# A change to a kernel

A Trainium2 kernel in raw Bass. Each change is traced through the code before it is run; then its result is given, and at the end why.

## The inputs

From the reference program:

~~~python
D_MODEL = 1024
BATCH = 1
SEQ = 256
DEPTH = 2
N_EVEN = (DEPTH + 1) // 2
N_ODD = DEPTH // 2
D_PLE = 256
D_FF = 2816
EPS = 1e-6
N_NORMS = 5
NEG_BIG = -1e30
F_MIN = 1e-6
LB_MAX = 0.999
A_HEADS = 8
A_HEAD_DIM = 64
A_WIDTH = A_HEADS * A_HEAD_DIM
A_CHUNK = 128
B_HEADS = 4
B_KEY_DIM = 128
B_VAL_DIM = 128
B_KW = B_HEADS * B_KEY_DIM
B_VW = B_HEADS * B_VAL_DIM
B_CHUNK = 64
EVEN_IN = 2 * A_WIDTH + 2 * B_KW + 2 * B_VW
EVEN_OUT = A_WIDTH + B_VW
C_HEADS = 8
C_NOPE = 128
C_ROPE = 64
C_V = 128
C_QK = C_NOPE + C_ROPE
Q_LORA = 384
KV_LORA = 256
ODD_IN = Q_LORA + KV_LORA + C_ROPE
ATTN_BLOCK = 128
ROPE_THETA = 10000.0
ATTN_SCALE = C_QK ** -0.5
DEPTH_2 = 1
ATTN_HEADS = 6
ATTN_HEAD_DIM = 64
ATTN_WIDTH = ATTN_HEADS * ATTN_HEAD_DIM
MOBA_BLOCK = 256
MOBA_TOPK = 3
MOBA_QUERY_CHUNK = 64
SSD_HEADS = 6
SSD_HEAD_DIM = 64
SSD_WIDTH = SSD_HEADS * SSD_HEAD_DIM
SSD_GROUPS = 2
SSD_STATE = 128
SSD_CONV = 4
SSD_CHUNK = 128
XBC_WIDTH = SSD_WIDTH + 2 * SSD_GROUPS * SSD_STATE
def setup_inputs(seed=0):
    out = dict(first_inputs(seed))
    for name, value in second_inputs(seed + 1).items():
        if name != "x":
            out[name + "_2"] = value
    return out
def setup_inputs(seed=0):
    import zlib
    import numpy as np
    out = dict(_drawn_inputs(seed))
    spreads = {}
    factors = {'gmlp_v_norm': 8.0,
     'gmlp_b_s': 8.0,
     'hgrn_out_norm': 8.0,
     'mla_q_a_norm': 8.0,
     'mla_kv_a_norm': 8.0,
     'mla_q_norm': 8.0,
     'mla_k_norm': 8.0,
     'conv_b_2': 7.12,
     'd_skip_2': 23.657,
     'ssd_norm_2': 15.111,
     'norm_ffn_2': 2.918,
     'norm_mix_2': 3.086,
     'dt_bias_2': 2.812,
     'a_log_2': 3.428,
     'pool_scale_2': 8.0}
    for name, (base, spread) in spreads.items():
        noise = np.random.default_rng([zlib.crc32(name.encode()), seed]).standard_normal(out[name].shape)
        drawn = base * np.exp(spread * noise) if base else spread * noise
        out[name] = __import__('jax').numpy.asarray(drawn.astype(out[name].dtype))
    for name, factor in factors.items():
        out[name] = (out[name] * factor).astype(out[name].dtype)
    return out
~~~

## The kernel

This version passes the check below. Parts that the changes do not touch are left out, as marked.

~~~python
import math
from contextlib import ExitStack
import concourse.bass as bass
from concourse import mybir
class Steps:
    def __init__(self, sem, names, calls=1):
        self.sem, self.names, self.calls, self.said = sem, names, calls, 0
    def after(self, name, call=0):
        return call * len(self.names) + self.names.index(name) + 1
    def done(self, instruction, name, call=0):
        self.said += 1
        assert self.said == self.after(name, call), (name, self.names[(self.said - 1) % len(self.names)])
        instruction.then_inc(self.sem, 1)
def build_block(nc, io, out):
    f32, f32r, i32 = mybir.dt.float32, mybir.dt.float32r, mybir.dt.int32
    ALU, ACT, AX = mybir.AluOpType, mybir.ActivationFunctionType, mybir.AxisListType
    P = 128
    T, D = io["x"].shape[1:]
    TT = T // P
    KT = D // P
    FF = io["ffn_w_gate"].shape[3]
    HC = 256
    NCH = FF // HC
    EPS = 1e-6
    assert T == 256 and D == 1024 and FF % HC == 0
    SLOT = 2048
    RING = 3
    FFN_SLOTS = 3 * NCH
# ... lines 29 to 31 left out
    for name in PLAN:
        base.append(total)
# ... lines 34 to 37 left out
    for name in PLAN:
        call_base.append([])
        bank_base.append([])
        for c, n in enumerate(FEATURES_OF[name]):
            call_base[-1].append(calls_so_far)
            bank_base[-1].append(banks_so_far)
# ... lines 44 to 48 left out
    with ExitStack() as stack:
        def sb(name, shape, dt=f32):
            return stack.enter_context(nc.sbuf_tensor(name, shape, dt))
        def sem(name):
            return stack.enter_context(nc.semaphore(name))
        SPARE = 10240
        SUM1, SUM2, SUM3, HIGH1, HIGH2, HIGH3 = (1536 + SLOT * i for i in range(6))
        MIX = 1536 + 6 * SLOT
# ... lines 57 to 62 stand in the diff
        x = sb("x_rows", [P, TT, D])
        xn = sb("xn", [P, TT, D])
# ... lines 65 to 68 left out
        prod_h = sb("prod_h", [P, 2, T], f32r)
        prod_l = sb("prod_l", [P, 2, T], f32r)
# ... lines 71 to 77 left out
        ones = sb("ones", [P, P])
        mean_sq = sb("mean_sq", [P, TT])
        rstd = sb("rstd", [P, TT])
        minus_half = sb("minus_half", [P, 16])
# ... lines 82 to 90 stand in the diff
        ssd_gain = sb("ssd_gain", [P, 384])
        pool_gain = sb("pool_gain", [P, 256])
# ... lines 93 to 102 left out
        arena = sb("arena", [P, 20552])
        ps = stack.enter_context(nc.psum_tensor("ps", [P, 8, 512], f32))
        def bank(b, w=512):
            return ps[:, b, 0:w]
# ... lines 107 to 112 left out
        weights_used = sem("weights_used")
# ... lines 114 to 120 left out
        cols_ready = sem("cols_ready")
# ... lines 122 to 127 left out
        turned = sem("turned")
# ... lines 129 to 134 left out
        prod_ready = sem("prod_ready")
        prod_turned = sem("prod_turned")
        blocks_ready = sem("blocks_ready")
        blocks_out = sem("blocks_out")
        blocks_moved = sem("blocks_moved")
        prod_high = sem("prod_high")
        prod_low = sem("prod_low")
# ... lines 142 to 144 left out
        sum_loaded = [sem(f"sum_loaded{j}") for j in range(2)]
        sum_ready, sum_high, sum_low = sem("sum_ready"), sem("sum_high"), sem("sum_low")
# ... lines 147 to 153 stand in the diff
            def __init__(self, s):
                self.sem, self.n = s, 0
# ... lines 156 to 159 left out
        act_link, dve_link, pool_link = Chain(act_chain), Chain(dve_chain), Chain(pool_chain)
# ... lines 161 to 171 left out
        for s, name in enumerate(PLAN):
# ... lines 173 to 176 left out
            if name == "hybrid":
                for j in range(2):
# ... lines 179 to 194 stand in the diff
        summed = [base[s] + PLACE["sum", g] for s, name in enumerate(PLAN) if name == "ffn" for g in PAIRS]
        spare = {base[s] + u: u for s in range(1, len(PLAN)) if PLAN[s - 1] == "ple" for u in range(2)}
# ... lines 197 to 202 left out
        def split_high(act, n):
# ... lines 204 to 209 left out
            if n in summed:
                act.wait_ge(last_sum_ready, summed.index(n) + 1)
# ... lines 212 to 217 left out
        def split_low(dve, n):
            if n < 2:
                for j, (ready, done) in enumerate(((first_high, first_low), (high_ready, split_ready))):
                    dve.wait_ge(ready, n + 1)
                    nc.vector.tensor_tensor(first_part(wl, n, j), first_part(raw, n, j), first_part(wh, n, j).bitcast(f32),
                                            ALU.subtract).then_inc(done, 1)
                return
            dve.wait_ge(high_ready, n + 1)
            nc.vector.tensor_tensor(low_of(n)[:, 0:width[n]], raw[:, n % RING, 0:width[n]],
                                    high_of(n)[:, 0:width[n]].bitcast(f32), ALU.subtract)\
              .then_inc(split_ready, 1)
        class Ahead:
            def __init__(self, split):
                self.split, self.n = split, 0
            def through(self, eng, n):
                while self.n <= min(n, total - 1):
                    self.split(eng, self.n)
                    self.n += 1
            def before(self, eng, n):
                self.through(eng, n + RING - 1)
        act_ahead, dve_ahead = Ahead(split_high), Ahead(split_low)
# ... lines 239 to 263 left out
        def project_out(pe, s, c, n, by_halves=True, rest=None, order=(0, 1, 2, 3)):
            for j in range(4):
# ... lines 266 to 270 left out
                for i, (kk, half, tt) in enumerate(pieces):
# ... lines 272 to 276 left out
                    if j == 1 and i == 3 and rest is not None:
                        rest()
                m.then_inc(weights_used, 1)
        def load_square(sp, n, w, order=(0, 1, 2, 3)):
            v = w.rearrange("(k p) n -> p k n", p=P)
            for s, b in enumerate(order):
# ... lines 283 to 289 left out
        def rows_product(pe, n, outs, first_of=None, halfway=None, after_k=None):
            for half in range(2):
                take_slot(pe, n + half)
                for kk in range(4):
                    if first_of is not None and kk % 2 == 0:
# ... lines 295 to 298 left out
                    if after_k is not None:
                        after_k(4 * half + kk)
                if half == 0 and halfway is not None:
                    halfway()
        def columns_product(pe, n, outs, w, first_of=None, halfway=None):
            for half in range(2):
                take_slot(pe, n + half)
                for kk in range(4):
                    if first_of is not None and kk % 2 == 0:
                        turned_by(pe, first_of, 0, 2 * half + kk // 2 + 1)
                    for j, o in enumerate(outs):
                        m = by_columns(o, 4 * half + kk, n + half, kk, w, j * P, half + kk == 0, half + kk == 4)
                m.then_inc(weights_used, 1)
                if half == 0 and halfway is not None:
# ... lines 313 to 403 left out
        def half_tile_dve(dve, s, tt, u, gain):
# ... lines 405 to 408 left out
            for k in range(4 * u, 4 * u + 4):
                m = nc.vector.scalar_tensor_tensor(out=htl[:, k, tt * P:(tt + 1) * P], in0=ps[:, 2 * tt + u, (k % 4) * P:(k % 4 + 1) * P],
                                                   scalar=cols[:, gain + k:gain + k + 1], in1=hth[:, k, tt * P:(tt + 1) * P].bitcast(f32),
                                                   op0=ALU.mult, op1=ALU.subtract)
            m.then_inc(cols_low, 1)
        def norm_act(act, s, gain, banks=(0, 1, 2, 3)):
# ... lines 415 to 420 left out
            elif PLAN[s] == "hybrid":
# ... lines 422 to 424 left out
            elif gain is not None:
# ... lines 426 to 452 left out
        def norm_dve(dve, s, gain, banks=(0, 1, 2, 3)):
# ... lines 454 to 459 left out
            elif PLAN[s] == "hybrid":
# ... lines 461 to 477 left out
        def rms_row_pe(pe, r, b):
            pe.wait_ge(r_steps, 3 * r + 1)
            for tt in range(TT):
                m = nc.tensor.matmul(ps[:, b, tt * P:(tt + 1) * P], ones[:, :], r_diag[:, tt, :], start=True, stop=True)
# ... lines 482 to 500 left out
        def ffn_load(sp, n, f, w_gate, w_up, w_down):
# ... lines 502 to 507 left out
            def down(slot, k0):
                v = raw_view(slot, 2, D)
                return [(v[:, j:j + 1, :], d[:, k0 + j:k0 + j + 1, :]) for j in range(2)]
            def load_far(sp, q, c):
                if q > 0:
                    sp.wait_ge(sums_used, 3 * q)
                for half, at in ((0, SUM1), (1, SUM3)):
                    v = arena[:, at:at + SLOT].rearrange("p (k n) -> p k n", k=4)
# ... lines 516 to 518 left out
            for i, (kind, c) in enumerate(ORDER):
                j = n + i
                if kind in ("a", "b"):
                    pieces = gate_up(raw_view(j, 4, 2 * HC), "ab".index(kind), c * HC)
                elif kind == "d":
                    pieces = down(j, 2 * c)
                elif kind == "b11":
                    pieces = gate_up(raw_view(j, 4, 2 * HC), 0, c * HC)
                elif kind == "b21":
                    pieces = gate_up(raw_view(j, 4, 2 * HC), 1, c * HC)
                elif kind == "b22":
# ... lines 530 to 534 left out
                elif kind != "sum":
                    if j == 2:
                        sp.wait_ge(raw_loaded[0], 32)
                    load_slot(sp, j, pieces)
                for q, g in enumerate(PAIRS):
# ... lines 540 to 546 stand in the diff
            return (1, 2) if c - 2 in PAIRS else (0, 1)
        def far(c):
            return c - 1 in PAIRS
        def mixed(j):
            return arena[:, MIX + 512 * j:MIX + 512 * (j + 1)].rearrange("p (k t) -> p k t", k=4)
        near_1, far_1 = (xn[:, t, 512:1024] for t in range(2))
        far_0 = arena[:, FAR_ROWS:FAR_ROWS + 2 * HC]
        diag = arena[:, R_DIAG:R_DIAG + TT * P].rearrange("p (t n) -> p t n", t=TT)
        def product_rows(c, tt):
            if far(c):
                return (far_0, far_1)[tt]
            if c in PAIRS:
                return (bank(0), near_1)[tt]
            return bank(gate_banks(c)[tt])
        def row_scale(c, tt):
            return 1.0 if far(c) or (c in PAIRS and tt == 1) else rstd[:, tt:tt + 1]
# ... lines 563 to 569 stand in the diff
            def gate_up(place, k, banks=(0, 1)):
                m = by_rows([bank(b) for b in banks], k, place, k % 4, 2 * HC, k == 0, k == KT - 1)
                if k % 4 == 3:
                    m.then_inc(weights_used, 1)
            def down(c, halfway=None):
                first, last, place = c == 0, c == NCH - 1, n + PLACE["d", c]
                h, l = (last_h, last_l) if last else product_home(c)
                pe.wait_ge(prod_low, f * NCH + TURN.index(c) + 1)
                take_slot(pe, place)
                pieces = [(kk, tt, half) for kk in range(2) for tt in range(TT) for half in range(2)]
                if last:
                    pieces.sort(key=lambda v: (v[1], v[2]) if s == FINAL else v[2])
                for i, (kk, tt, half) in enumerate(pieces):
                    at = kk * D + half * 512
                    m = product(bank(4 + 2 * tt + half), h[:, tt, kk * P:(kk + 1) * P], l[:, tt, kk * P:(kk + 1) * P],
                                wh[:, place % RING, at:at + 512], wl[:, place % RING, at:at + 512],
                                first and kk == 0, last and kk == 1)
                    if last and s == FINAL and i in (3, 5):
                        m.then_inc(final_ready, 1)
                    elif last and i == 3:
                        m.then_inc(half_ready, 1)
                    if halfway is not None and i == 3:
                        halfway()
                m.then_inc(weights_used, 1)
            def turn_product(b=2):
                for tt in range(TT):
                    for kk in range(2):
                        at = tt * HC + kk * P
                        m = nc.tensor.transpose(ps[:, b, at:at + P], prod[:, tt, kk * P:(kk + 1) * P], ident[:, :])
                m.then_inc(prod_turned, 1)
# ... lines 600 to 603 left out
            def first_by_features(pe):
# ... lines 605 to 626 left out
                for b in range(4):
# ... lines 628 to 631 left out
                    elif b in (0, 2) or s == 0:
# ... lines 633 to 639 left out
            def first_by_tiles(pe):
                for tt in range(TT):
# ... lines 642 to 653 left out
                            m.then_inc(weights_used, 1)
                    if tt == 0:
# ... lines 656 to 673 stand in the diff
                    w = slice(kk * 512, (kk + 1) * 512)
                    m = product(bank(b), rows_h(kk), rows_l(kk), w_h[:, w], w_l[:, w], first and kk == 0, last and kk == 3, not first)
# ... lines 676 to 682 left out
            def of_slot(kind, c):
                p = n + PLACE[kind, c]
                take_slot(pe, p)
                return wh[:, p % RING, :], wl[:, p % RING, :]
            def of_sum(high, low):
                return arena_r[:, high:high + SLOT], arena_r[:, low:low + SLOT]
# ... lines 689 to 694 stand in the diff
                pe.wait_ge(prod_ready, f * NCH + TURN.index(c - 1) + 1)
                quarter(0, *near[0], *of_slot("b11", c), True, True).then_inc(weights_used, 1)
# ... lines 697 to 699 left out
                quarter(0, *near[1], *of_slot("b21", c), False, True).then_inc(weights_used, 1)
                pe.wait_ge(sum_low, 3 * q + 3)
# ... lines 702 to 732 stand in the diff
                if s + 1 in ple_of:
# ... lines 734 to 745 stand in the diff
                for tt in tiles or product_tiles(c):
                    if far(c):
                        act.wait_ge(combined, 5 * pair_of(c - 1) + (4, 3)[tt])
                    elif c in PAIRS:
                        act.wait_ge(prod_ready, f * NCH + TURN.index(c))
                        if tt == 1:
                            act.wait_ge(combined, 5 * pair_of(c) + 5)
                    else:
                        act.wait_ge(weights_used, n + PLACE["b", c] + 1)
                    nc.scalar.activation(silu_g[:, tt, :], product_rows(c, tt)[:, 0:HC], ACT.Silu, scale=row_scale(c, tt)).then_inc(silu_ready, 1)
# ... lines 756 to 780 stand in the diff
                act.wait_ge(mix_ready, f + 1)
                nc.scalar.activation(arena_r[:, MIX_HIGH:MIX_HIGH + 4 * 512], arena[:, MIX:MIX + 4 * 512], ACT.Copy)
                v = arena_r[:, MIX_HIGH + 4 * 512:MIX_HIGH + 5 * 512].rearrange("p (k t) -> p k t", k=4)
                nc.scalar.activation(v, rows_turned[:, 4:KT, P:T], ACT.Copy).then_inc(mix_high, 1)
            def sum_high_of(c, j, high, at):
                act.wait_ge(sum_ready, 3 * pair_of(c) + j)
                nc.scalar.activation(arena_r[:, high:high + SLOT], arena[:, at:at + SLOT], ACT.Copy).then_inc(sum_high, 1)
            def evict(c, j):
                if j == 0:
                    act.wait_ge(weights_used, n + PLACE["b11", c] + 1)
# ... lines 791 to 794 left out
            def through(kind, c):
                act_ahead.through(act, n + PLACE[kind, c])
# ... lines 797 to 803 left out
            if s == 0:
                act.wait_ge(cols_turned, 2)
                nc.scalar.activation(cols[:, MIX2:ROWS_A], ps[:, 5, MIX2:ROWS_A], ACT.Copy).then_inc(cols_ready, 1)
                nc.scalar.activation(conv_cols[:, :], ps[:, 5, P:P + ROWS_B], ACT.Copy).then_inc(cols_ready, 1)
# ... lines 808 to 874 stand in the diff
            def multiply(c):
                for i, tt in enumerate(product_tiles(c)):
                    dve.wait_ge(silu_ready, TT * (f * NCH + TURN.index(c)) + i + 1)
                    m = nc.vector.scalar_tensor_tensor(out=prod[:, tt, :], in0=product_rows(c, tt)[:, HC:2 * HC], scalar=row_scale(c, tt),
                                                       in1=silu_g[:, tt, :], op0=ALU.mult, op1=ALU.mult)
# ... lines 880 to 893 stand in the diff
                                        high[:, :, :].bitcast(f32), ALU.subtract).then_inc(prod_low, 1)
            def pair_of(c):
                return len(PAIRS) * f + PAIRS.index(c)
            def row_diagonals():
                rms(dve, s)
                for tt in range(TT):
                    m = nc.vector.tensor_scalar(diag[:, tt, :], ident[:, :], rstd[:, tt:tt + 1], None, ALU.mult)
                m.then_inc(mix_diag, 1)
            def turned_rows():
                dve_link(dve, nc.vector.tensor_tensor(rows_turned, hth[:, :, :].bitcast(f32), htl[:, :, :].bitcast(f32), ALU.add))
# ... lines 904 to 910 stand in the diff
                dve_link(dve, nc.vector.tensor_tensor(mixed(1), mixed(0), a11, ALU.subtract))
                nc.vector.tensor_tensor(mixed(3), mixed(1), a12, ALU.add).then_inc(mix_ready, 1)
            def mix_low_parts():
                dve.wait_ge(mix_high, f + 1)
                nc.vector.tensor_tensor(arena_r[:, MIX:MIX + 4 * 512], arena[:, MIX:MIX + 4 * 512],
                                        arena_r[:, MIX_HIGH:MIX_HIGH + 4 * 512].bitcast(f32), ALU.subtract)
                at = MIX_HIGH + 4 * 512
                nc.vector.tensor_tensor(arena_r[:, MIX + 4 * 512:MIX + 5 * 512].rearrange("p (k t) -> p k t", k=4), rows_turned[:, 4:KT, P:T],
                                        arena_r[:, at:at + 512].bitcast(f32).rearrange("p (k t) -> p k t", k=4), ALU.subtract).then_inc(mix_low, 1)
            def raw_of(kind, c):
                p = n + PLACE[kind, c]
                dve.wait_ge(raw_loaded[p % RING], 32 * loads_through(p))
                return raw[:, p % RING, :]
            def sum_of(at):
                return arena[:, at:at + SLOT]
            def far_sum(c):
                q = pair_of(c)
                for loaded in sum_loaded:
                    dve.wait_ge(loaded, 32 * (q + 1))
                nc.vector.tensor_tensor(sum_of(SUM3), sum_of(SUM3), sum_of(SUM1), ALU.add).then_inc(sum_ready, 1)
            def near_sums(c):
                q = pair_of(c)
                w = raw_of("b11", c)
                dve.wait_ge(sum_ready, 3 * q + 1)
                dve.wait_ge(mix_low, f + 1)
                nc.vector.tensor_tensor(sum_of(SUM1), sum_of(SUM1), w, ALU.add).then_inc(sum_ready, 1)
                nc.vector.tensor_tensor(sum_of(SUM2), sum_of(SUM3), w, ALU.add).then_inc(sum_ready, 1)
            def last_sum(c):
                p = n + PLACE["sum", c]
                dve.wait_ge(split_ready, p - RING + 1)
                dve.wait_ge(sum_ready, 3 * pair_of(c) + 3)
                nc.vector.tensor_tensor(raw[:, p % RING, :], sum_of(SUM2), raw_of("b21", c), ALU.add).then_inc(last_sum_ready, 1)
            def sum_low_of(c, j, high, at):
                dve.wait_ge(sum_high, 3 * pair_of(c) + j)
                if j == 1:
                    dve.wait_ge(sum_ready, 3 * pair_of(c) + 3)
                if j == 3:
                    dve.wait_ge(last_sum_ready, pair_of(c) + 1)
                nc.vector.tensor_tensor(arena_r[:, at:at + SLOT], arena[:, at:at + SLOT], arena_r[:, high:high + SLOT].bitcast(f32),
                                        ALU.subtract).then_inc(sum_low, 1)
            def combine(c, j):
                q = 5 * pair_of(c)
                if j == 0:
                    dve.wait_ge(evicted, 2 * pair_of(c) + 2)
                    m = nc.vector.tensor_tensor(far_1, far_1, bank(3), ALU.subtract)
                elif j == 1:
                    dve.wait_ge(sums_used, 3 * pair_of(c) + 3)
                    m = nc.vector.tensor_tensor(near_1, near_1, bank(1), ALU.add)
                elif j == 2:
                    dve.wait_ge(combined, q + 2)
                    m = nc.vector.tensor_tensor(far_1, far_1, near_1, ALU.subtract)
                elif j == 3:
                    dve.wait_ge(weights_used, n + PLACE["b22", c] + 1)
                    m = nc.vector.tensor_tensor(far_0, bank(2), near_1, ALU.subtract)
                else:
                    dve.wait_ge(weights_used, n + PLACE["sum", c] + 1)
                    m = nc.vector.tensor_tensor(near_1, near_1, bank(3), ALU.add)
                m.then_inc(combined, 1)
            def through(kind, c):
                dve_ahead.through(dve, n + PLACE[kind, c])
# ... lines 971 to 976 left out
            if s == 0:
                dve.wait_ge(cols_ready, 3)
                nc.vector.tensor_tensor(lb[:, 0, :], cols[:, LB:LB + 4], cols[:, LB:LB + 4], ALU.subtract).then_inc(lb_steps, 1)
            multiply(0)
            row_diagonals()
            if s == 0:
                dve.wait_ge(lb_steps, 2)
                dve_link(dve, nc.vector.reciprocal(lb[:, 2, :], lb[:, 1, :]))
                dve_link(dve, nc.vector.tensor_tensor(lb[:, 2, :], lb[:, 2, :], lb[:, 1, :], ALU.mult))
# ... lines 986 to 1007 stand in the diff
                    combine(c, 2)
                    combine(c, 3)
                    multiply(c + 1)
# ... lines 1011 to 1053 stand in the diff
                turn_dve(dve, s + 1, 0, 2, dst=p_low, dst_h=p_high, banks=(3,))
            if s != FINAL:
                add_result(dve, s, 0.5 if f < 4 else 1.0)
        rows_turned = arena[:, SUM2:SUM2 + KT * T].rearrange("p (k t) -> p k t", k=KT)
# ... lines 1058 to 1060 left out
        last_h, last_l = hth[:, KT - 2:KT, :], htl[:, KT - 2:KT, :]
# ... lines 1062 to 1068 left out
        final_sq = arena[:, 1536:1536 + TT * D].rearrange("p (t n) -> p t n", t=TT)
        last_sq = arena[:, 4096:4097]
# ... lines 1071 to 1077 left out
        p_rows = arena[:, 0:TT * HC].rearrange("p (t n) -> p t n", t=TT)
        ple_sq = arena[:, 1536:1536 + TT * D].rearrange("p (t n) -> p t n", t=TT)
        gained = arena[:, 5120:5120 + TT * D].rearrange("p (t n) -> p t n", t=TT)
        ple_ms = arena[:, 4096:4096 + 2 * TT]
        ple_warm = arena[:, 4104:4105]
        ple_rs = arena[:, 4100:4100 + TT]
        gain_row = arena[:, 512:512 + D]
# ... lines 1085 to 1095 left out
        def ple_pe(pe, s, l):
# ... lines 1097 to 1101 left out
            for tt in range(TT):
                for kk in range(2):
                    for half in range(2):
                        c = kk * D + half * 512
                        m = product(bank(2 * tt + half), p_high[:, kk, tt * P:(tt + 1) * P], p_low[:, kk, tt * P:(tt + 1) * P],
# ... lines 1107 to 1123 left out
            for tt in range(TT):
                for j in (2, 3):
# ... lines 1126 to 1129 left out
                    for i, (kk, half) in enumerate(pieces):
# ... lines 1131 to 1145 left out
        def ple_act(act, s, l):
# ... lines 1147 to 1151 left out
            nc.scalar.activation(ple_warm, ones[:, 0:1], ACT.Sigmoid)
# ... lines 1153 to 1239 left out
        def repeated(v, axis, n):
            v = v.unsqueeze(axis)
            return v.broadcast_to([n if i == axis else d for i, d in enumerate(v.shape)])
# ... lines 1243 to 2435 left out
        def hybrid_act(act, s):
# ... lines 2437 to 2486 left out
            def row_high(j):
                act.wait_ge(HA_PE.sem, HA_PE.after(f"rows_turned{j}"))
# ... lines 2489 to 2529 left out
        def hybrid_dve(dve, s):
# ... lines 2531 to 2629 left out
            def low(k, n_k, src):
                return nc.vector.tensor_tensor(htl[:, k:k + n_k, :].rearrange("p k t -> p (k t)"), src,
                                               hth[:, k:k + n_k, :].bitcast(f32).rearrange("p k t -> p (k t)"), ALU.subtract)
# ... lines 2633 to 2712 left out
        def load_rows(q, which):
            for dst, at, v in which:
                q.dma_start(dst[at:at + v.shape[0], :], v).then_inc(gains_rows_loaded if v is PARAM_ROWS[0][2] else rows_loaded, 16)
# ... lines 2716 to 2742 left out
        def final_act(act):
            for tt, o, at, name in ((0, slice(0, D), mean_sq[:, 0:1], "0"), (1, slice(0, HD), mean_sq[:, 1:2], "1a"),
                                    (1, slice(HD, D), last_sq, "1b")):
                act.wait_ge(FIN_DVE.sem, FIN_DVE.after("sum" + name))
# ... lines 2747 to 2784 left out
        def _(pool):
# ... lines 2786 to 2792 left out
            nc.gpsimd.memset(ones[:, :], 1.0).then_inc(consts_ready, 1)
# ... lines 2794 to 2807 left out
        def _(act):
            load_rows(act, PARAM_ROWS)
            act.wait_ge(cols_turned, 1)
            nc.scalar.activation(cols[:, 0:MIX2], ps[:, 7, 0:MIX2], ACT.Copy).then_inc(cols_ready, 1)
            act.wait_ge(cols_ready, 1)
# ... lines 2813 to 2829 left out
        def _(dve):
            dve.wait_ge(cols_ready, 1)
# ... lines 2832 to 2883 left out
~~~

## The check

Each version is built for the chip and then run in the instruction-level simulator with its race detector on. The run must end, and the outputs must be finite and agree with the reference within bounds. A version can fail by a data race, a semaphore race, a deadlock, NaN or inf, wrong values, a read of memory that it has not written, or a refusal by the build. The simulator fills memory that was never written with NaN and refuses most reads of bytes that still belong to an earlier tile.

## Change 1, to the kernel above

~~~diff
--- before.py
+++ after.py
@@ -57,6 +57,7 @@
         MIX_HIGH = MIX + 5 * 4 * P
         FAR_ROWS = MIX_HIGH + 5 * 4 * P
         R_DIAG = FAR_ROWS + 2 * HC
+        MOVED = R_DIAG + TT * P
         raw = sb("raw", [P, RING, SLOT])
         wh = sb("wh", [P, RING, SLOT], f32r)
         wl = sb("wl", [P, RING, SLOT], f32r)
@@ -82,9 +83,8 @@
         p_high = sb("p_high", [P, 2, T], f32r)
         p_low = sb("p_low", [P, 2, T], f32r)
         prod_blocks = xn[:, 0, 0:512]
-        bounce = nc.dram_tensor("bounce", [P, 512], f32).ap()
+        bounce = [nc.dram_tensor(f"bounce{j}", [P, 512], f32).ap() for j in range(2)]
         prod_moved = xn[:, 1, 0:512]
-        moved_tiles = prod_moved.rearrange("p (q g t) -> p g q t", q=4, g=4)
         vnorm = sb("vnorm", [P, 512])
         onorm = sb("onorm", [P, 128])
         qk_norm = sb("qk_norm", [P, 2, 64])
@@ -147,7 +147,7 @@
         last_sum_ready = sem("last_sum_ready")
         sums_used = sem("sums_used")
         mix_diag, mix_row, mix_ready = sem("mix_diag"), sem("mix_row"), sem("mix_ready")
-        mix_high, mix_low = sem("mix_high"), sem("mix_low")
+        mix_taken, mix_high, mix_low = sem("mix_taken"), sem("mix_high"), sem("mix_low")
         evicted, combined = sem("evicted"), sem("combined")
         act_chain, dve_chain, pool_chain = sem("act_chain"), sem("dve_chain"), sem("pool_chain")
         class Chain:
@@ -179,16 +179,18 @@
                     width[base[s] + 2 + j] = 4 * 384
                     width[base[s] + 4 + j] = 4 * 262
         PAIRS = (5,)
-        ORDER = [("a", 0), ("b", 0), ("a", 1), ("b", 1), ("d", 0)]
-        waiting, c = [1], 2
-        while c < NCH - 1:
+        ORDER, waiting, c = [], [], 0
+        while c < NCH:
             if c in PAIRS:
                 ORDER += [("b11", c), ("b21", c), ("b22", c), ("d", waiting.pop(0)), ("sum", c)]
-                waiting, c = [c + 1, c], c + 2
+                waiting, c = waiting + [c + 1, c], c + 2
             else:
-                ORDER += [("a", c), ("b", c)] + [("d", w) for w in waiting]
-                waiting, c = [c], c + 1
-        ORDER += [("a", c), ("b", c)] + [("d", w) for w in waiting] + [("d", c)]
+                ORDER += [("a", c), ("b", c)]
+                if len(waiting) > 1:
+                    ORDER.append(("d", waiting.pop(0)))
+                waiting, c = waiting + [c], c + 1
+        LAST_DOWN = [ORDER[-1][1]] + waiting
+        ORDER += [("d", w) for w in waiting]
         assert len(ORDER) == FFN_SLOTS
         PLACE = {what: i for i, what in enumerate(ORDER)}
         TURN = [c for kind, c in ORDER if kind == "d"]
@@ -540,7 +542,9 @@
                     if i == PAIR_LOADS[g]:
                         sp.wait_ge(weights_used, n + 2)
                         load_far(sp, len(PAIRS) * f + q, g)
-        PAIR_LOADS = {g: (7 if q == 0 else PLACE["d", PAIRS[0]]) for q, g in enumerate(PAIRS)}
+        PAIR_LOADS = {g: max(6, PLACE["a", g - 1]) for g in PAIRS}
+        def early_low(c, k):
+            return TURN.index(c) - 2 > TURN.index(k) + 1
         def gate_banks(c):
             if c == 1:
                 return (2, 3)
@@ -563,7 +567,11 @@
         def product_tiles(c):
             return (1, 0) if far(c) else (0, 1)
         def product_home(c):
-            return (p_high, p_low) if far(c) else (prod_h, prod_l)
+            return (p_high, p_low) if TURN.index(c) % 2 else (prod_h, prod_l)
+        def moved_home(c):
+            return arena[:, MOVED:MOVED + 512] if TURN.index(c) % 2 else prod_moved
+        def moved_tiles(c):
+            return moved_home(c).rearrange("p (q g t) -> p g q t", q=4, g=4)
         def prod_tiles(v):
             return v[:, :, :].rearrange("p t (k q m) -> p (t k) q m", k=2, q=4)
         def ffn_pe(pe, n, s, f):
@@ -656,18 +664,20 @@
                         turn_tile(pe, s, 1, 0)
                         turn_tile(pe, s, 1, 1)
             def plain(c, between=None):
+                if c - 2 in PAIRS:
+                    pe.wait_ge(combined, 5 * (len(PAIRS) * f + PAIRS.index(c - 2)) + 4)
+                elif c > 1:
+                    pe.wait_ge(prod_ready, f * NCH + TURN.index(0 if c == 2 else c - 1) + 1)
                 for half, kind in enumerate("ab"):
                     take_slot(pe, n + PLACE[kind, c])
                     for kk in range(4):
                         gate_up(n + PLACE[kind, c], 4 * half + kk, gate_banks(c))
                     if half == 0 and between is not None:
                         between()
-            def turn_first():
-                pe.wait_ge(prod_ready, f * NCH + 1)
-                turn_product(0)
+            def spread_rstd():
                 pe.wait_ge(mix_diag, f + 1)
                 for tt in range(TT):
-                    m = nc.tensor.matmul(ps[:, 1, tt * P:(tt + 1) * P], ones[:, :], diag[:, tt, :], start=True, stop=True)
+                    m = nc.tensor.matmul(ps[:, 7, tt * P:(tt + 1) * P], ones[:, :], diag[:, tt, :], start=True, stop=True)
                 m.then_inc(mix_row, 1)
             def quarter(b, rows_h, rows_l, w_h, w_l, first, last):
                 for kk in range(4):
@@ -689,6 +699,7 @@
             def pair(c):
                 q = len(PAIRS) * f + PAIRS.index(c)
                 near = [of_tile(v, 0, 0) for v in (hth, htl)], [of_tile(v, 0, 1) for v in (hth, htl)]
+                pe.wait_ge(prod_ready, f * NCH + TURN.index(c - 1))
                 pe.wait_ge(mix_low, f + 1)
                 pe.wait_ge(sum_low, 3 * q + 1)
                 quarter(3, *of_mix(2), *of_sum(HIGH3, SUM3), True, True).then_inc(sums_used, 1)
@@ -702,31 +713,27 @@
                 quarter(1, *of_mix(1), *of_sum(HIGH2, SUM2), True, True).then_inc(sums_used, 1)
                 pe.wait_ge(evicted, 2 * q + 2)
                 quarter(2, *of_mix(3), *of_slot("b22", c), False, True).then_inc(weights_used, 1)
-                down(c - 1)
+                down(ORDER[PLACE["b22", c] + 1][1])
                 pe.wait_ge(combined, 5 * q + 1)
                 quarter(3, *of_mix(4), *of_slot("sum", c), False, True).then_inc(weights_used, 1)
-                pe.wait_ge(combined, 5 * q + 4)
             if after_ple(s):
                 first_by_tiles(pe)
             else:
                 first_by_features(pe)
-            plain(1, turn_first)
-            if s == 0:
-                pe.wait_ge(cols_ready, 3)
-            down(0)
-            pe.wait_ge(prod_ready, f * NCH + 2)
-            pe.wait_ge(mix_ready, f + 1)
-            waiting, c = [1], 2
+            plain(1, spread_rstd)
+            c = 2
             while c < NCH - 1:
                 if c in PAIRS:
                     pair(c)
-                    waiting, c = [c + 1, c], c + 2
+                    c += 2
                 else:
                     plain(c)
-                    for w in waiting:
-                        down(w)
-                    pe.wait_ge(prod_ready, f * NCH + TURN.index(c) + 1)
-                    waiting, c = [c], c + 1
+                    if c == 2:
+                        pe.wait_ge(mix_taken, f + 1)
+                        if s == 0:
+                            pe.wait_ge(cols_ready, 3)
+                    down(ORDER[PLACE["b", c] + 1][1])
+                    c += 1
             def turn_last():
                 pe.wait_ge(prod_ready, (f + 1) * NCH)
                 turn_product()
@@ -734,12 +741,10 @@
                     pe.wait_ge(p_loaded, 16 * (ple_of[s + 1] + 1))
                     turn_bank(0, 2, p_rows, 3)
             plain(NCH - 1)
-            if len(waiting) == 1:
-                down(waiting[0], turn_last)
-            else:
-                down(waiting[0])
-                turn_last()
-                down(waiting[1])
+            for w in LAST_DOWN[:-2]:
+                down(w)
+            turn_last()
+            down(LAST_DOWN[-2])
             down(NCH - 1)
         def ffn_act(act, n, s, f):
             def silu(c, tiles=None):
@@ -756,25 +761,25 @@
             def pair_of(c):
                 return len(PAIRS) * f + PAIRS.index(c)
             def moves(c):
-                return f * (NCH - 2) + TURN.index(c)
+                return f * (NCH - 1) + TURN.index(c) + 1
             def move_out(c):
                 act.wait_ge(blocks_ready, moves(c))
-                act.dma_start(bounce, prod_blocks).then_inc(blocks_out, 16)
+                act.dma_start(bounce[TURN.index(c) % 2], prod_blocks).then_inc(blocks_out, 16)
             def move_in(c):
                 act.wait_ge(blocks_out, 16 * moves(c))
                 if TURN.index(c) > 1:
-                    act.wait_ge(prod_low, f * NCH + TURN.index(c))
-                act.dma_start(prod_moved.rearrange("p (q c) -> p q c", q=4),
-                              bounce.rearrange("(q n) (r c) -> (n r) q c", q=4, r=4)).then_inc(blocks_moved, 16)
+                    act.wait_ge(prod_low, f * NCH + TURN.index(c) - 1)
+                act.dma_start(moved_home(c).rearrange("p (q c) -> p q c", q=4),
+                              bounce[TURN.index(c) % 2].rearrange("(q n) (r c) -> (n r) q c", q=4, r=4)).then_inc(blocks_moved, 16)
             def moved(c):
                 act.wait_ge(blocks_moved, 16 * moves(c))
             def high(c):
                 moved(c)
-                if not far(c) and PLACE["d", c] > 4:
-                    act.wait_ge(weights_used, n + max(PLACE["d", w] for w in TURN[:TURN.index(c)] if not far(w)) + 1)
-                nc.scalar.activation(prod_tiles(product_home(c)[0]), moved_tiles, ACT.Copy).then_inc(prod_high, 1)
+                if TURN.index(c) > 1:
+                    act.wait_ge(weights_used, n + PLACE["d", TURN[TURN.index(c) - 2]] + 1)
+                nc.scalar.activation(prod_tiles(product_home(c)[0]), moved_tiles(c), ACT.Copy).then_inc(prod_high, 1)
             def high_turned(i, b, to):
-                act.wait_ge(prod_turned, 2 * f + i)
+                act.wait_ge(prod_turned, f + i)
                 nc.scalar.activation(to[:, :, :], bank(b).rearrange("p (t k) -> p t k", t=TT), ACT.Copy)\
                   .then_inc(prod_high, 1)
             def mix_high_parts():
@@ -808,67 +813,66 @@
                 act.wait_ge(lb_steps, 1)
                 nc.scalar.activation(lb[:, 1, :], lb[:, 0, :], ACT.Exp).then_inc(lb_steps, 1)
             rms(act, s)
+            def next_of(c):
+                return TURN[TURN.index(c) + 1]
             silu(0)
-            through("d", 0)
-            high_turned(1, 0, prod_h)
+            act_ahead.through(act, n + 4)
+            move_out(0)
             act_ahead.through(act, n + 5)
+            move_in(0)
             silu(1)
+            high(0)
             act_ahead.through(act, n + 6)
             move_out(1)
+            move_in(1)
             mix_high_parts()
-            move_in(1)
-            act_ahead.through(act, n + 7)
-            high(1)
-            late, c = None, 2
+            c = 2
             while c < NCH - 1:
                 if c in PAIRS:
+                    k = ORDER[PLACE["b22", c] + 1][1]
                     evict(c, 0)
-                    high(c - 1)
-                    through("d", c - 1)
+                    high(next_of(k))
+                    through("d", k)
                     evict(c, 1)
                     through("sum", c)
                     silu(c + 1)
                     act_ahead.through(act, n + PLACE["sum", c] + 1)
                     move_out(c + 1)
-                    silu(c, (0,))
+                    silu(c)
                     move_in(c + 1)
                     act_ahead.through(act, n + PLACE["sum", c] + 2)
-                    silu(c, (1,))
+                    move_out(c)
                     act_ahead.through(act, n + PLACE["sum", c] + 3)
-                    high(c + 1)
-                    move_out(c)
-                    act_ahead.through(act, n + PLACE["sum", c] + 4)
+                    if early_low(c, k):
+                        high(TURN[TURN.index(c) - 2])
                     move_in(c)
-                    late, c = c, c + 2
+                    c += 2
                     continue
-                pair_next = c + 1 in PAIRS
-                if pair_next:
+                k = ORDER[PLACE["b", c] + 1][1]
+                if c + 1 in PAIRS:
                     sum_high_of(c + 1, 1, HIGH3, SUM3)
-                    through("b11", c + 1)
+                act_ahead.through(act, n + PLACE["a", c] + 3)
+                if c + 1 in PAIRS:
                     sum_high_of(c + 1, 2, HIGH1, SUM1)
                     sum_high_of(c + 1, 3, HIGH2, SUM2)
-                elif late is None:
-                    through("a", c + 1)
+                high(next_of(k))
                 silu(c)
-                if late is not None:
-                    high(late)
-                    through("a", c + 1)
-                    late = None
-                through(*(("b21", c + 1) if pair_next else ("b", c + 1)))
+                act_ahead.through(act, n + PLACE["b", c] + 3)
                 move_out(c)
-                if pair_next:
-                    through("b22", c + 1)
+                act_ahead.through(act, n + PLACE["d", k] + 3)
                 move_in(c)
-                if not pair_next:
-                    through("d", c)
-                    high(c)
                 c += 1
+            act_ahead.through(act, n + PLACE["a", c] + 3)
+            if len(LAST_DOWN) < 5:
+                high(LAST_DOWN[1])
             silu(c)
-            if late is not None:
-                high(late)
+            for k, after in zip(LAST_DOWN, LAST_DOWN[2:-1]):
+                act_ahead.through(act, n + PLACE["d", k] + 2)
+                high(after)
             act_ahead.through(act, n + FFN_SLOTS)
-            high_turned(2, 2, last_h)
+            high_turned(1, 2, last_h)
             if s + 1 in ple_of:
+                act.wait_ge(prod_low, f * NCH + NCH - 2)
                 turn_act(act, s + 1, 0, 2, dst=p_high, banks=(3,))
             act_ahead.before(act, n + FFN_SLOTS - 1)
         def ffn_dve(dve, n, s, f):
@@ -880,14 +884,14 @@
                 m.then_inc(prod_ready, 1)
             def turn_blocks(c):
                 dve.wait_ge(prod_ready, f * NCH + TURN.index(c) + 1)
-                if TURN.index(c) > 1:
-                    dve.wait_ge(blocks_out, 16 * (f * (NCH - 2) + TURN.index(c) - 1))
+                if TURN.index(c) > 0:
+                    dve.wait_ge(blocks_out, 16 * (f * (NCH - 1) + TURN.index(c)))
                 nc.vector.transpose(prod_blocks.rearrange("p (r g t) -> p g r t", r=4, g=4),
                                     prod[:, :, :].rearrange("p t (k n r) -> p (t k) r n", k=2, r=4)).then_inc(blocks_ready, 1)
             def low(c):
                 h, l = product_home(c)
                 dve.wait_ge(prod_high, f * NCH + TURN.index(c) + 1)
-                nc.vector.tensor_tensor(prod_tiles(l), moved_tiles, prod_tiles(h).bitcast(f32), ALU.subtract).then_inc(prod_low, 1)
+                nc.vector.tensor_tensor(prod_tiles(l), moved_tiles(c), prod_tiles(h).bitcast(f32), ALU.subtract).then_inc(prod_low, 1)
             def low_turned(c, b, to, high):
                 dve.wait_ge(prod_high, c + (f * NCH + 1))
                 nc.vector.tensor_tensor(to[:, :, :], bank(b).rearrange("p (t k) -> p t k", t=TT),
@@ -904,7 +908,10 @@
             def mix_rows():
                 v = rows_turned
                 dve.wait_ge(mix_row, f + 1)
-                dve_link(dve, nc.vector.tensor_tensor(v, v, repeated(bank(1, T), 1, KT), ALU.mult))
+                nc.vector.tensor_tensor(v, v, repeated(bank(7, T), 1, KT), ALU.mult).then_inc(mix_taken, 1)
+            def mix():
+                v = rows_turned
+                dve.wait_ge(mix_taken, f + 1)
                 a11, a12, a21, a22 = (v[:, 4 * half:4 * half + 4, tt * P:(tt + 1) * P] for tt in range(TT) for half in range(2))
                 nc.vector.tensor_tensor(mixed(2), a11, a21, ALU.subtract)
                 dve_link(dve, nc.vector.tensor_tensor(mixed(0), a21, a22, ALU.subtract))
@@ -986,22 +993,25 @@
                 dve_link(dve, nc.vector.tensor_tensor(lb[:, 0, :], lb[:, 2, :], lb[:, 2, :], ALU.subtract))
                 dve_link(dve, nc.vector.tensor_scalar(lb[:, 0, :], lb[:, 0, :], 0.0, 0.999, ALU.max, ALU.min))
                 dve_link(dve, nc.vector.tensor_scalar(lb[:, 1, :], lb[:, 0, :], -1.0, 1.0, ALU.mult, ALU.add))
+            def next_of(c):
+                return TURN[TURN.index(c) + 1]
+            turn_blocks(0)
             dve_ahead.through(dve, n + 4)
             turned_rows()
-            low_turned(0, 0, prod_l, prod_h)
+            mix_rows()
             dve_ahead.through(dve, n + 5)
-            mix_rows()
+            mix()
             multiply(1)
             turn_blocks(1)
-            far_sum(PAIRS[0])
+            low(0)
             dve_ahead.through(dve, n + 6)
             mix_low_parts()
-            dve_ahead.through(dve, n + 7)
-            low(1)
-            late, c = None, 2
+            c = 2
             while c < NCH - 1:
                 if c in PAIRS:
-                    through("d", c - 1)
+                    k = ORDER[PLACE["b22", c] + 1][1]
+                    low(next_of(k))
+                    through("d", k)
                     combine(c, 0)
                     through("sum", c)
                     combine(c, 1)
@@ -1011,43 +1021,39 @@
                     turn_blocks(c + 1)
                     dve_ahead.through(dve, n + PLACE["sum", c] + 1)
                     combine(c, 4)
-                    dve_ahead.through(dve, n + PLACE["sum", c] + 2)
                     multiply(c)
                     turn_blocks(c)
-                    low(c + 1)
-                    dve_ahead.through(dve, n + PLACE["sum", c] + 4)
-                    late, c = c, c + 2
+                    dve_ahead.through(dve, n + PLACE["sum", c] + 3)
+                    if early_low(c, k):
+                        low(TURN[TURN.index(c) - 2])
+                    c += 2
                     continue
-                pair_next = c + 1 in PAIRS
-                if pair_next:
-                    if c + 1 != PAIRS[0]:
-                        far_sum(c + 1)
+                k = ORDER[PLACE["b", c] + 1][1]
+                if c + 1 in PAIRS:
+                    far_sum(c + 1)
                     near_sums(c + 1)
-                    sum_low_of(c + 1, 1, HIGH3, SUM3)
-                    through("b11", c + 1)
-                elif late is None:
-                    through("a", c + 1)
+                else:
+                    dve_ahead.through(dve, n + PLACE["a", c] + 3)
+                low(next_of(k))
                 multiply(c)
                 turn_blocks(c)
-                if late is not None:
-                    low(late)
-                    through("a", c + 1)
-                    late = None
-                if pair_next:
+                if c + 1 in PAIRS:
+                    sum_low_of(c + 1, 1, HIGH3, SUM3)
+                    dve_ahead.through(dve, n + PLACE["a", c] + 3)
                     sum_low_of(c + 1, 2, HIGH1, SUM1)
-                    through("b21", c + 1)
+                dve_ahead.through(dve, n + PLACE["b", c] + 3)
+                if c + 1 in PAIRS:
                     last_sum(c + 1)
                     sum_low_of(c + 1, 3, HIGH2, SUM2)
-                    through("b22", c + 1)
-                    low(c)
-                else:
-                    through("b", c + 1)
-                    through("d", c)
-                    low(c)
+                dve_ahead.through(dve, n + PLACE["d", k] + 3)
                 c += 1
+            dve_ahead.through(dve, n + PLACE["a", c] + 3)
+            if len(LAST_DOWN) < 5:
+                low(LAST_DOWN[1])
             multiply(NCH - 1)
-            if late is not None:
-                low(late)
+            for k, after in zip(LAST_DOWN, LAST_DOWN[2:-1]):
+                dve_ahead.through(dve, n + PLACE["d", k] + 2)
+                low(after)
             dve_ahead.through(dve, n + FFN_SLOTS)
             low_turned(NCH - 1, 2, last_l, last_h)
             if s + 1 in ple_of:
~~~

### Trace

1. Hunks in order.
 - `MOVED = R_DIAG + TT * P`: new 512-column arena region.
 - `bounce` becomes two DRAM tensors. `moved_tiles` becomes a function.
 - `mix_taken` is a new semaphore.
 - `ORDER`, `LAST_DOWN`: each down product now runs about two chunks late.
 - `PAIR_LOADS`, `early_low`: load point of the far sums and a scheduling test.
 - `product_home`, `moved_home`: chosen by parity of `TURN.index(c)`.
 - `plain`: new PE waits. `spread_rstd` uses bank 7.
 - `pair`: one wait added at the head, `combined` removed from the tail. PE main loop and tail rewritten.
 - ACT: `moves`, `move_out`, `move_in`, `high` and the loop rewritten; new wait before `turn_act`.
 - DVE: `turn_blocks`, `low`, `mix_rows`/`mix` and the loop rewritten.

2. Plan by hand, NCH = 2816/256 = 11. ORDER is a0 b0 a1 b1 | a2 b2 d0 | a3 b3 d1 | a4 b4 d2 | b11 b21 b22 d3 sum | a7 b7 d4 | a8 b8 d6 | a9 b9 d5 | a10 b10 d7 | d8 d9 d10: 4+9+5+12+3 = 33 = FFN_SLOTS. LAST_DOWN = [7,8,9,10]. TURN = [0,1,2,3,4,6,5,7,8,9,10]. PLACE of d0, d1, d2, d3 = 6, 9, 12, 16.

3. Space. SUM1 is 1536, MIX 1536+12288 = 13824, MIX_HIGH 16384, FAR_ROWS 18944, R_DIAG 19456, MOVED 19712, its end 20224. The arena has 20552 columns, so it fits and touches none of the named regions.

4. Bank 7 in `spread_rstd`: can `down(0)` overwrite it before DVE reads it? PE waits `mix_taken, f + 1` before `down(0)`, and `mix_rows` posts that on its read of `bank(7, T)`. At s == 0, bank 5 is held by `cols_ready, 3`. Both waits precede the first down product.

5. Gate banks. plain(2) reuses banks 0 and 1 after `prod_ready` 1, so chunk 0 has been read. plain(3) waits for 3, chunk 2. Pair 5 waits for 4 and then, before bank 0, for 5. plain(7) uses banks 1 and 2 and waits for `combined` 4, which covers combine 1 and 3. plain(8) waits for prod_ready 8, which covers multiply(5) on bank 0. plain(10) waits for 10. No bank is taken early.

6. Deadlock through the ring of three. At c = 2 ACT runs through slot 7 (needs slot 4 used), then 8, then 9 (needs d0 used). PE's down(0) needs `prod_low` 1, and low(0) is in DVE's prologue. At c = 4 `last_sum` needs slot 14 split; DVE runs through b4+3 = 14 first, and ACT reaches 14 after silu(4), whose PE inputs do not wait on the sum. down(3) in the pair needs low(3), done at c = 4. In the tail down(7) needs low(7), done at c = 9; high(9) needs d7 used. No cycle appears.

7. silu_g and prod reuse. silu(1) follows move_out(0), which waits blocks_ready 1, itself after multiply(0). silu(2) follows high(1), hence turn_blocks(1). silu(5) follows move_out(6). Each reader has finished.

8. Counts. turn_blocks runs for 10 chunks, matching `f * (NCH - 1)`. low runs 10 times plus low_turned, so prod_low totals 11. prod_turned rises once per ffn, matching `f + i`.

9. `blocks_out`: can two outgoing moves overlap? move_out(c) waits for turn_blocks(c), and that waits `blocks_out, 16 * (f * (NCH - 1) + TURN.index(c))`, so the earlier move has landed. One is in flight at a time.

10. `blocks_moved`: can two incoming moves overlap? ACT's early order is move_in(0), silu(1), high(0), move_in(1), then high(1), move_in(2), then high(2), move_in(3). `high` begins with `moved(c)`, so one is in flight through chunk 4.

11. The pair trip, c = 5, k = 3. high(4) waits blocks_moved 80 (f = 0). Then silu(6), move_out(6), silu(5), move_in(6) (index 5), move_out(5). `early_low(5, 3)` is 6 - 2 > 3 + 1, that is 4 > 4, false, so the guarded `high` call is skipped. Its waits are `blocks_out` 112 and `prod_low` 5, the latter being low(4). Neither is a wait on `blocks_moved`, move_in(6)'s own count; turn_blocks(5) depends on outgoing moves only.

12. At c = 7 ACT calls high(6), which waits `blocks_moved` 96. If `blocks_out` 112 does not cover move_in(6), two DMAs can be in flight, each adding 16 to the same semaphore from 80. The Trainium skill's DMA page says that two in-flight DMAs sharing a semaphore let such a wait pass on the later one's increments, and that completion is not FIFO per issuing engine. Then wait 96 could be met by move_in(5). The old code ran `high(c + 1)` before move_out(c) and kept them apart.

13. The order recurs: at c = 7 move_in(7) is issued before high(5) waits 112, since its own `prod_low` 6 covers chunk 6 only. High(7) with move_in(8), and high(8) with move_in(9), repeat that order.

14. The two bounce buffers. move_out(7), index 7, overwrites bounce[1], last read by move_in(6). If `blocks_out` 112 does not cover move_in(6), only the weak wait of step 12 stands between, and the buffer's safety inherits that ambiguity.

15. The tail with PLE. TURN.index(9) = 9 is odd, so chunk 9 lives in p_high and p_low. PE runs turn_last, then down(9), which reads p_high. ACT waits prod_turned, then `prod_low, f * NCH + NCH - 2` = 9, which covers indices 0 to 8 only, and calls `turn_act(... dst=p_high ...)`. `through(n + FFN_SLOTS)` needs only slot 30, d8, used. On the printed lines nothing holds that write until low(9) or down(9) has read p_high. The body of turn_act is left out, so an inner wait cannot be excluded, though the shown caller supplies none. This would be a data race at the end of an ffn followed by a PLE.

16. Weighing. Banks, ring and counts hold. Two possible faults stand: the shared `blocks_moved`, should two incoming DMAs overlap, met in the middle of the first ffn, and the overwritten p_high, met only at an ffn's end before a PLE. The first is met earlier and rests wholly on printed lines. The forecast is a semaphore race at the wait in high(6), with a data race on p_high as the next candidate.

Verdict before the run: it fails with a semaphore race (chance of passing: 6 in 100).

### Result

The version failed with a data race.

~~~text
RaceCondition: Single-core race (core 0)
WRITE(p_high) without proper synchronization with prior op READ(p_high) which is DVE instruction #319, but this WRITE is only synchronized with DVE instructions through #317.
Prior Instruction I-3533 : DVE TensorTensor wait:S[prod_high]>=21 out=[dt.float32r@p_low_set:[[512, 128], [1, 512]]] in=[dt.float32@arena_set+19712:[[20552, 128], [32, 4], [128, 4], [1, 32]], dt.float32@p_high_set:[[512, 128], [1, 512]]] op=AluOpType.subtract  update:S[prod_low]++1
Current Instruction I-1696 : ACT Activation wait:S[turned]>=17 out=[dt.float32r@p_high_set:[[512, 128], [1, 256]]] in=[dt.float32@ps_set+1536:[[4096, 128], [1, 256]], 0, 1, 0] func=ActivationFunctionType.Copy 
~~~

## Trying a fix

Step 15 found it: `prod_high` >= 21 is `low(9)` at f = 1, while `turn_act` follows only `prod_low` 20. Waiting for slot `("d", 9)` in `weights_used` also covers PE's reads. Steps 12 and 13 left `blocks_moved` in doubt; waiting for the earlier move settles that.

~~~diff
--- before.py
+++ after.py
@@ -770,4 +770,5 @@
                 if TURN.index(c) > 1:
                     act.wait_ge(prod_low, f * NCH + TURN.index(c) - 1)
+                    act.wait_ge(blocks_moved, 16 * (moves(c) - 1))
                 act.dma_start(moved_home(c).rearrange("p (q c) -> p q c", q=4),
                               bounce[TURN.index(c) % 2].rearrange("(q n) (r c) -> (n r) q c", q=4, r=4)).then_inc(blocks_moved, 16)
@@ -873,5 +874,5 @@
             high_turned(1, 2, last_h)
             if s + 1 in ple_of:
-                act.wait_ge(prod_low, f * NCH + NCH - 2)
+                act.wait_ge(weights_used, n + PLACE["d", LAST_DOWN[-2]] + 1)
                 turn_act(act, s + 1, 0, 2, dst=p_high, banks=(3,))
             act_ahead.before(act, n + FFN_SLOTS - 1)
~~~

PE's `down(9)` waits for `low(9)`, so its slot count orders both readers of `p_high` before ACT's write; `turn_dve` likely follows that write. ACT has split slot 31 and run `high(9)` already, so no cycle appears. The added `blocks_moved` wait needs only a DMA already issued. Left-out users of the arena's new region, or another fault in a later block, remain the main risk. Chance of passing: 76 in 100.

The patched version passed the check.

The pass bears out the `p_high` repair, but it tests the two waits only together, and the patched version was not run on a chip. "follows only `prod_low` 20" is too narrow: the write also waits `turned`. That `turn_dve` follows the write guesses at a left-out body. The patch cures the fault.

## Why change 1 failed

A write must be ordered after the last reader of its buffer on every engine; a count posted before that reader does not do that. Here the post of 20 comes from `low(8)`, whose home is `prod_h`. The rule is the race detector's, applied to the code's counts. The turns do not help: they follow `multiply(10)`, which DVE issues before `low(9)`.

Before the change only far chunks among an ffn's products used `p_high`, so the last product in it was chunk 6, long finished. A chip is exposed too: the Trainium skill's architecture page says that engines synchronise only through semaphores.

The trace in hindsight. Step 16 went wrong. It ranked `blocks_moved` above the `p_high` overwrite because it comes earlier. The failing run got past those waits in the first ffn, to f = 1, and reported nothing there.

Step 15 had the fault of the run: "covers indices 0 to 8 only". It then weakened it with a possible inner wait. The printed order `turn_last()` then `down(LAST_DOWN[-2])` already shows that waiting for the turns cannot cover `down(9)`.

Steps 11 to 13 recount the order: `high(6)` waits for 96 while `move_in(5)` may be in flight. A DMA's packets may be spread over engines, but `move_in(5)` first waits for all of `move_out(5)`'s increments, issued behind `move_in(6)` on the same engines, and by the DMA page each lands only after that engine's earlier writes, so that count does not mix both moves. The failing run's silence there fits that. The patched version issues an incoming move only after the one before has landed, which also settles step 14's bounce buffer.

To carry over. When a change alternates products between two homes and one home is reused by the next step, work out which home the last product gets and compare the guard's count with the post of that home's last reader, on the matmul side as well.
